# A change to a kernel

A Trainium2 kernel in raw Bass. Each change is traced through the code before it is run; then its result is given, and at the end why.

## The inputs

From the reference program:

~~~python
D_MODEL = 1024
BATCH = 1
SEQ = 512
DEPTH = 1
DEC_BATCH = 1
DEC_SEQ = 512
PAST_LEN = 128
HEAD_DIM = 64
MIX_WIDTH = D_MODEL
A_WIDTH = MIX_WIDTH // 2
B_WIDTH = MIX_WIDTH - A_WIDTH
A_HEADS = A_WIDTH // HEAD_DIM
A_KV_HEADS = A_HEADS // 4
A_GROUP = A_HEADS // A_KV_HEADS
B_HEADS = B_WIDTH // HEAD_DIM
Q_BLOCK = 128
GRID_W = 64
WIN_ROWS = 8
WIN_COLS = 16
ROPE_THETA = 10000.0
ROPE_AXIS_DIM = HEAD_DIM // 2
D_FF = 4 * D_MODEL
EPS = 1e-6
IN_COLS = A_WIDTH + 2 * A_KV_HEADS * HEAD_DIM + 3 * B_WIDTH
kernel_name = "hybrid_gqa_axialrope_natten_encoder"
_drawn_inputs = setup_inputs
def setup_inputs(seed: int = 0) -> dict:
    key = jax.random.key(seed)
    ks = jax.random.split(key, 16)
    f32 = jnp.float32
    def gain(k, shape):
        return (1.0 + 0.02 * jax.random.normal(k, shape)).astype(f32)
    def weight(k, shape, fan_in):
        return (jax.random.normal(k, shape) * fan_in ** -0.5).astype(f32)
    return {
        "x_prompt": jax.random.normal(ks[0], (BATCH, SEQ, D_MODEL), f32),
        "x_sample": jax.random.normal(ks[1], (DEC_BATCH, DEC_SEQ, D_MODEL), f32),
        "norm_attn_g": gain(ks[2], (DEPTH, D_MODEL)),
        "w_in": weight(ks[3], (DEPTH, D_MODEL, IN_COLS), D_MODEL),
        "q_norm_g": gain(ks[4], (DEPTH, HEAD_DIM)),
        "k_norm_g": gain(ks[5], (DEPTH, HEAD_DIM)),
        "nat_rel_bias": (0.1 * jax.random.normal(ks[6], (DEPTH, B_HEADS, 2 * WIN_ROWS - 1, 2 * WIN_COLS - 1))).astype(f32),
        "out_norm_a_g": gain(ks[7], (DEPTH, A_WIDTH)),
        "out_norm_b_g": gain(ks[8], (DEPTH, B_WIDTH)),
        "w_out": weight(ks[9], (DEPTH, MIX_WIDTH, D_MODEL), MIX_WIDTH),
        "norm_mlp_g": gain(ks[10], (DEPTH, D_MODEL)),
        "w_up": weight(ks[11], (DEPTH, D_MODEL, D_FF), D_MODEL),
        "w_down": weight(ks[12], (DEPTH, D_FF, D_MODEL), D_FF),
        "final_norm_g": gain(ks[13], (D_MODEL,)),
    }
def setup_inputs(seed=0):
    import zlib
    import numpy as np
    out = dict(_drawn_inputs(seed))
    spreads = {}
    factors = {'q_norm_g': 5.538,
     'k_norm_g': 4.674,
     'out_norm_a_g': 5.317,
     'out_norm_b_g': 5.513,
     'norm_mlp_g': 3.856,
     'final_norm_g': 2.729}
    for name, (base, spread) in spreads.items():
        noise = np.random.default_rng([zlib.crc32(name.encode()), seed]).standard_normal(out[name].shape)
        drawn = base * np.exp(spread * noise) if base else spread * noise
        out[name] = __import__('jax').numpy.asarray(drawn.astype(out[name].dtype))
    for name, factor in factors.items():
        out[name] = (out[name] * factor).astype(out[name].dtype)
    return out
~~~

## The kernel

This version passes the check below. Parts that the changes do not touch are left out, as marked.

~~~python
from contextlib import ExitStack
import numpy as np
import concourse.bass as bass
from concourse import mybir
F32 = mybir.dt.float32
F32R = mybir.dt.float32r
ALU = mybir.AluOpType
ACT = mybir.ActivationFunctionType
AX_X = mybir.AxisListType.X
P = 128
D = 1024
SEQ = 512
# ... lines 13 to 15 left out
TPB = NT // NB
DT = D // P
HD = 64
AH, KVH, BH = 8, 2, 8
GW, GH = 64, 8
# ... lines 21 to 26 left out
QA0, KA0, VA0 = 0, AH * HD, AH * HD + KVH * HD
# ... lines 28 to 33 left out
VW = HD + 1
BROW, BLEN, BPAD = 2 * WC - 1, 480, 7
NZ = 2 * WC - 1
KW = 256
# ... lines 38 to 40 left out
PC = 512
RAW_SLOTS = 4
W_SLOTS = 4
FC = 512
NCHUNK = FF // FC
FT = FC // P
# ... lines 47 to 53 left out
HD_SLOTS = 3
# ... lines 55 to 59 left out
A_BANKS, OB_BANK, PT_BANK, PREP_BANK, OA_BANK, B_BANK = (0, 1, 2), 3, 4, 5, 6, 7
# ... lines 61 to 87 left out
class Block:
    def __init__(self, what, weight, col0, width, seqs, banks, weave=None, weave_at=1):
        self.what, self.weight, self.col0, self.width = what, weight, col0, width
        self.seqs, self.banks = seqs, banks
        self.weave, self.weave_at = weave, weave_at
# ... lines 93 to 99 stand in the diff
    Block("kb", "w_in", KB0, 512, (0, 1), FM_BANKS),
    Block("vb", "w_in", VB0, 512, (1,), [4, 5, 6, 7]),
    Block("vb", "w_in", VB0, 512, (0,), [0, 1, 2, 3]),
] + [
    Block("out", "w_out", half * PC, PC, (b,), [(4 * (2 * b + half) + j) % OUT_BANKS for j in range(4)],
          {(0, 0): (1, 1), (1, 0): (2, 0)}.get((b, half)), 3 if b == 0 else 1)
    for b in range(NB) for half in range(2)
] + [
    Block("up", "w_up", 0, PC, (0,), [0, 1, 2, 3], (2, 1)),
    Block("up", "w_up", 0, PC, (1,), [4, 5, 6, 7]),
# ... lines 110 to 114 left out
S_CH = NCHUNK - 1
VERS = 7
PER_UP, PER_DOWN = DT, 2 * VERS
PER_CHUNK = PER_UP + PER_DOWN
LAST = PIECE_DOWN + S_CH * PER_CHUNK - PER_UP
W_USED_LAST = PIECE_DOWN + (S_CH - 1) * (PER_UP - 2)
UC = FC // 2
U_SLOT = {"A11": 0, "A12": 1, "S2": 2, "S1": 3, "S3": 4, "S4": 0, "A22": 1}
PRODUCTS = ["A11", "A12", "S2", "S1", "S3", "S4", "A22"]
POOL_LOW = ("S4", "A22")
def hi_order(c):
    return ("A11 A12 S2 S1 S3 S4 A22" if c == 0 else "A11 S3 A12 S2 S1 S4 A22").split()
def low_no(c, name, kt):
    names = POOL_LOW if name in POOL_LOW else [x for x in hi_order(c) if x not in POOL_LOW]
    return 2 * len(names) * c + 2 * list(names).index(name) + kt
def high_no(c, name, kt):
    return 2 * VERS * c + 2 * hi_order(c).index(name) + kt
def block_of(c, s):
    first, second = (s // 2) % 2, s // 4
    half, b = (first, second) if c == 0 else (second, first)
    return 2 * b + half, s % 2
# ... lines 136 to 139 left out
def down_piece(c, v, kt):
    return up_piece(c, PER_UP) + 2 * v + kt
DOWN_PIECES = {down_piece(c, v, kt) for c in range(S_CH) for v in range(VERS) for kt in range(2)}
def raw_no(n):
    if n < PIECE_DOWN:
        return n
    c, k = divmod(n - PIECE_DOWN + PER_UP, PER_CHUNK)
# ... lines 147 to 158 stand in the diff
    col, row = t // GH, t % GH
    half = HD // 4
    freqs = (10000.0 ** (-np.arange(half, dtype=np.float32) / np.float32(half))).astype(np.float32)
    cos = np.zeros((SEQ, 2, 2, half), np.float32)
    sin = np.zeros((SEQ, 2, 2, half), np.float32)
    for axis, pos in enumerate((row, col)):
# ... lines 165 to 179 left out
def encoder_program(nc, xs_in, w_in, bias_tab, w_gains, final_gain, qk_gains, w_out, w_up, w_down,
                    rope_c, mask_c, ident_c, ys_out):
    with ExitStack() as ctx:
        def sb(name, shape, dt=F32, where=ctx):
            return where.enter_context(nc.sbuf_tensor(name, shape, dt))
        def sem(name):
            return ctx.enter_context(nc.semaphore(name))
        ident = sb("ident", [P, P])
        space = ExitStack()
        b21_1 = sb("b21_1", [P, PC], F32, space)
        space.close()
        turnB = sb("turnB", [P, PTB_SLOTS, KW])
        space = ExitStack()
        k_lo1_1 = sb("k_lo1_1", [P, KVH, SEQ], F32R, space)
        space.close()
        space = ExitStack()
        b22 = sb("b22", [P, 2, PC], F32, space)
        space.close()
# ... lines 198 to 204 left out
        space = ExitStack()
# ... lines 206 to 209 left out
        space.close()
        w_raw = sb("w_raw", [P, RAW_SLOTS, PC])
        w_hi = sb("w_hi", [P, W_SLOTS, PC], F32R)
        w_lo = sb("w_lo", [P, W_SLOTS, PC], F32R)
        w_pad = sb("w_pad", [P, 24])
        space = ExitStack()
# ... lines 216 to 218 left out
        space.close()
        biasm = sb("biasm", [P, 3, BH, KW])
        space = ExitStack()
# ... lines 222 to 225 left out
        space.close()
        space = ExitStack()
        b12 = sb("b12", [P, 2, PC], F32, space)
        b21_0 = sb("b21_0", [P, PC], F32, space)
        space.close()
        rope = sb("rope", [P, 2, TPB, HD])
        qkg = sb("qkg", [P, 4, HD])
        tab = sb("tab", [P, 4, TPB, HD])
        hss = sb("hss", [P, NT, AH + KVH])
        space = ExitStack()
        rt = sb("rt", [P, 3, QKW], F32, space)
# ... lines 237 to 245 stand in the diff
        u_hi = sb("u_hi", [P, FT, TOK], F32R, space)
        u_lo = sb("u_lo", [P, FT, TOK], F32R, space)
        relu = sb("relu", [P, 2, PC], F32, space)
        sq = sb("sq", [P, 2, PC], F32, space)
        space.close()
        space = ExitStack()
        uv_hi = sb("uv_hi", [P, 5, 2, SEQ], F32R, space)
        uv_lo = sb("uv_lo", [P, 5, 2, SEQ], F32R, space)
        space.close()
        space = ExitStack()
        below_s3 = sb("below_s3", [P, 9, 2, SEQ], F32, space)
        s3 = sb("s3", [P, 2, SEQ], F32, space)
        space.close()
        pj = sb("pj", [P, NT, TMW])
        space = ExitStack()
        mask = sb("mask", [P, 3, NZ * GH], F32, space)
        bias_raw = sb("bias_raw", [P, BH, GH * NZ], F32, space)
        space.close()
        space = ExitStack()
        qkb_1 = sb("qkb_1", [P, 2 * BH * HD // P, SEQ], F32, space)
        qkb_0 = sb("qkb_0", [P, 2 * BH * HD // P, SEQ], F32, space)
        space.close()
        space = ExitStack()
        xr_low = sb("xr_low", [P, TPB, D], F32, space)
        turnA_1 = sb("turnA_1", [P, PTA_SLOTS, SEQ], F32, space)
        space.close()
        xr = sb("xr", [P, NT, D])
        space = ExitStack()
# ... lines 274 to 282 left out
        space.close()
        space = ExitStack()
# ... lines 285 to 290 left out
        ps = [ctx.enter_context(nc.psum_tensor(f"ps{i}", [P, PC], F32)) for i in range(8)]
# ... lines 292 to 314 left out
        lo_split = sem("lo_split")
        w_used = sem("w_used")
# ... lines 317 to 352 left out
        down_full = sem("down_full")
        relu_done = sem("relu_done")
        sq_done = sem("sq_done")
        s3_done = sem("s3_done")
        s12_done = sem("s12_done")
        s4_done = sem("s4_done")
# ... lines 359 to 367 stand in the diff
        block = ctx.enter_context(nc.Block())
        def over(ap, axis, n):
            shape = list(ap.shape)
# ... lines 371 to 375 left out
        def w_piece(n):
            blk, d = BLOCKS[n // DT], n % DT
            dram = {"w_in": w_in, "w_out": w_out, "w_up": w_up}[blk.weight]
            return dram[d * P:(d + 1) * P, blk.col0:blk.col0 + blk.width], blk.width
        def free_slot(eng, n):
            m = n - W_SLOTS
# ... lines 382 to 384 left out
            if m < PIECE_DOWN:
                eng.wait_ge(w_used, m + 1)
            elif c == S_CH:
                eng.wait_ge(w_used, W_USED_LAST + k + 1)
            elif k >= PER_UP:
                eng.wait_ge(down_full, full_down(c, (k - PER_UP) // 2, 3))
            elif k % 4 == 3:
                eng.wait_ge(up_full, full_up(c, k // 4 * 4 + 3))
            else:
                eng.wait_ge(w_used, PIECE_DOWN + (c - 1) * (PER_UP - 2) + k - k // 4 + 1)
# ... lines 395 to 399 left out
        def u_source(name, kt):
            if name == "S3":
                return s3[:, kt, :]
            return sqf[:, {"A11": 0, "S2": 0, "A12": 1, "S4": 1, "S1": 2, "A22": 3}[name], kt, :]
# ... lines 404 to 406 left out
        def wait_bank(eng, full_before, pos, nbanks, last_piece):
            if pos < nbanks - 1:
                eng.wait_ge(bank_full, full_before + (pos + 1))
            else:
                eng.wait_ge(w_used, last_piece + 1)
# ... lines 412 to 420 left out
        def _(sp):
            def load_x(t, dst, landed):
                sp.dma_start(dst, tok_rows(xs_in[t // TPB], t)).then_inc(landed, 16)
            def load_piece(n, src, width):
                raw = raw_no(n)
                if raw >= RAW_SLOTS:
# ... lines 427 to 429 left out
                    sp.wait_ge(lo_split, before + 1)
                dst = w_raw[:, raw % RAW_SLOTS, 0:width]
                if len(src.shape) == 3:
                    dst = dst.rearrange("p (k c) -> p k c", k=2)
                sp.dma_start(dst, src).then_inc(w_landed[raw % RAW_SLOTS], 16)
# ... lines 435 to 458 left out
            def load_stack(head):
# ... lines 460 to 464 left out
                for part, dst in enumerate((slice(0, HD), slice(HD, P))):
                    sp.dma_start(stk_at(head)[dst, 0, :].bitcast(F32), stg[rows, part, :].bitcast(F32)).then_inc(landed, 16)
                    sp.dma_start(stk_at(head)[dst, 1:3, :].bitcast(F32), stg[rows, 2:4, :].bitcast(F32)).then_inc(landed, 16)
# ... lines 468 to 485 left out
            sp.wait_ge(w_used, PIECE_OUT - DT)
# ... lines 487 to 490 left out
            sp.wait_ge(w_used, PIECE_OUT)
# ... lines 492 to 518 left out
            def load_b(c, n):
                r0, c0 = c * FC + (n // 2) * UC, (n % 2) * PC
                for kt in range(2):
                    dst = (b11[:, kt, :], b12[:, kt, :], (b21_0, b21_1)[kt][:, :], b22[:, kt, :])[n]
                    sp.dma_start(dst, w_down[r0 + kt * P:r0 + (kt + 1) * P, c0:c0 + PC]).then_inc(b_landed[n], 16)
# ... lines 524 to 528 left out
            def load_up(c, p):
                half, pp = p // 4, p % 4
# ... lines 531 to 533 left out
            for c in range(1, S_CH):
# ... lines 535 to 537 left out
                for n, v in ((0, 2), (1, 4), (3, 5), (2, 6)):
                    sp.wait_ge(lo_split, down_piece(c - 1, v, 1) + 1)
# ... lines 540 to 543 left out
            for k in range(DT + 2 * FT):
                if k == 4:
                    sp.wait_ge(lo_split, down_piece(S_CH - 1, 5, 1) + 1)
# ... lines 547 to 549 left out
                else:
                    half, kd = (k - DT) // FT, (k - DT) % FT
# ... lines 552 to 569 left out
        def norm_dst(m, t, c0, c1):
            dst = xn[:, t % 2, c0:c1]
# ... lines 572 to 593 left out
        def norm_bank(m, t, j):
            banks = NORM_BANKS[m, t // TPB]
# ... lines 596 to 598 left out
        def h_hi(k, b, c0, c1):
            return hT[b][:, 0, k, c0:c1]
        def h_lo(k, b, c0, c1):
# ... lines 602 to 627 left out
        def pe_norm(pe, m, t):
            e = m * NT + t
            nbanks = len(NORM_BANKS[m, t // TPB])
            pe.wait_ge(xn_ready, norm_no(m, t) + 1)
            if 2 * (t % TPB) >= nbanks:
                pe.wait_ge(hT_lo_ready, 2 * e - nbanks + 2)
            elif e % TPB == 0 and e:
                pe.wait_ge(hT_lo_ready, 2 * e)
            for j in range(2):
                for d in range(4):
                    last = nc.tensor.transpose(norm_bank(m, t, j)[:, d * P:(d + 1) * P],
                                               xn[:, t % 2, (4 * j + d) * P:(4 * j + d + 1) * P], ident[:, :])
                last.then_inc(xT_ready, 1)
# ... lines 641 to 648 left out
        def woven(blk, k, mine, lag):
            if blk.weave:
                m, b = blk.weave
                first = blk.weave_at
                if first + 1 <= k < first + 1 + TPB:
                    lag(m, b * TPB + k - first - 1)
                for i in range(TPB):
                    if k == (i if i < 2 else first - 1 + i):
                        mine(m, b * TPB + i)
# ... lines 658 to 670 left out
        def dve_split(dve, n, slot, width=PC, g=None):
# ... lines 672 to 677 left out
            ins.then_inc(lo_split, 1)
# ... lines 679 to 700 left out
        def a_bank(ev):
            return ps[A_BANKS[A_EVENT_NO[ev] % len(A_BANKS)]]
# ... lines 703 to 708 left out
        def _(pe):
# ... lines 710 to 713 left out
            def one_product(slot, k, last_k, kind, lhs, pos, bank, seqs, width=PC):
                lhs_hi, lhs_lo = lhs
                if kind == "tm":
                    t = seqs[0] * TPB + pos
                    at = (k, t // TPB, (t % TPB) * P, (t % TPB + 1) * P)
                    return three(ps[bank][:, 0:width], lhs_hi(*at), lhs_lo(*at), w_hi[:, slot, 0:width],
                                 w_lo[:, slot, 0:width], k == 0, k == last_k)
                j, b = (pos // 2, pos % 2) if len(seqs) == 2 else (pos, seqs[0])
                return three(ps[bank][:, :], w_hi[:, slot, j * P:(j + 1) * P], w_lo[:, slot, j * P:(j + 1) * P],
                             lhs_hi(k, b, 0, SEQ), lhs_lo(k, b, 0, SEQ), k == 0, k == last_k)
            def products(slot, k, last_k, kind, lhs, banks, seqs, bank_wait, width=PC):
                for pos, bank in enumerate(banks):
                    if k == 0:
                        bank_wait(pos, bank)
                    mm = one_product(slot, k, last_k, kind, lhs, pos, bank, seqs, width)
                    if pos == len(banks) - 1:
                        mm.then_inc(w_used, 1)
                    elif k == last_k:
                        mm.then_inc(bank_full, 1)
            def last_two_products(slot_of_piece, last_k, kind, lhs, banks, seqs):
                for pos, bank in enumerate(banks):
                    for k in (last_k - 1, last_k):
                        mm = one_product(slot_of_piece(k), k, last_k, kind, lhs, pos, bank, seqs)
                        if pos == len(banks) - 1:
                            mm.then_inc(w_used, 1)
                        elif k == last_k:
                            mm.then_inc(bank_full, 1)
            def run_block(i, bank_wait, also=None):
# ... lines 742 to 748 stand in the diff
                    if blk.weave and blk.weave_at <= k < blk.weave_at + TPB:
                        pe_norm(pe, blk.weave[0], blk.weave[1] * TPB + k - blk.weave_at)
                    if also:
                        also(k)
                if paired:
                    pe.wait_ge(lo_split, (i + 1) * DT)
# ... lines 755 to 762 stand in the diff
            def after_norm0(pos, bank):
# ... lines 764 to 769 stand in the diff
                return wait
            def after_fm(evacs):
                def wait(pos, bank):
# ... lines 773 to 788 left out
            def turn_prep(n):
# ... lines 790 to 795 left out
                for q in range(TPB):
                    last = nc.tensor.transpose(ps[prep_bank(n)][:, q * P:(q + 1) * P], pj[:, b * TPB + q, c0:c0 + P],
# ... lines 798 to 831 left out
            def score_b(n):
# ... lines 833 to 839 left out
                for part in (1, 2):
                    mm = nc.tensor.matmul(ps[B_BANK][:, 0:KW], stk_at(head)[:, 0, q * P:(q + 1) * P],
                                          stk_at(head)[:, part, k0:k0 + KW], start=(part == 1), stop=(part == 2))
                mm.then_inc(sB_done, 1)
# ... lines 844 to 853 left out
            def values_a(u):
# ... lines 855 to 859 left out
                for k in range(TPB):
                    mm = nc.tensor.matmul(ps[OA_BANK][:, q * VW:(q + 1) * VW],
                                          turn_slot(u - q + k)[:, q * P:(q + 1) * P],
                                          pj[:, b * TPB + k, c0:c0 + VW], start=(k == 0), stop=(k == TPB - 1))
                mm.then_inc(vA_done, 1)
            def values_b(n):
# ... lines 866 to 875 left out
                for k in range(nk):
# ... lines 877 to 880 left out
                    mm = nc.tensor.matmul(ps[OB_BANK][:, q * VW:(q + 1) * VW],
                                          turnB[:, n % PTB_SLOTS, k * P:(k + 1) * P], v, start=(k == 0),
                                          stop=(k == nk - 1))
                mm.then_inc(vB_done, 1)
# ... lines 885 to 912 left out
            def out_wait(i):
                def wait(pos, bank):
                    if i in (0, 2):
                        wait_turned(1, (i // 2) * TPB + pos)
                    if i == 0 and BLOCKS[N_PJ].banks[pos] == OB_BANK:
# ... lines 918 to 932 left out
            def up(c):
                for p in range(PER_UP):
                    n = up_piece(c, p)
# ... lines 936 to 942 stand in the diff
                            k = p % 4 * 2 + kt
                            mm = three(ps[s][:, :], up_part(w_hi, n % W_SLOTS, kt)[:, cols],
                                       up_part(w_lo, n % W_SLOTS, kt)[:, cols], h_hi(k, b, 0, SEQ), h_lo(k, b, 0, SEQ),
                                       k == 0, k == DT - 1)
                        if p % 4 == 3:
                            mm.then_inc(up_full, 1)
                        elif s % 4 == 3:
                            mm.then_inc(w_used, 1)
            def product(c, v, bank0, tile_wait, first, last):
                name = PRODUCTS[v]
                low = uv_lo_pool if name in POOL_LOW else uv_lo_ready
                pe.wait_ge(uv_hi_ready, high_no(c, name, 1) + 1)
                pe.wait_ge(low, low_no(c, name, 1) + 1)
                pe.wait_ge(lo_split, down_piece(c, v, 1) + 1)
                for t in range(TPB):
                    tile_wait(t)
                    for kt in range(2):
                        slot = down_piece(c, v, kt) % W_SLOTS
                        tok = slice(t * P, (t + 1) * P)
                        mm = three(ps[bank0 + t][:, :], uv_hi[:, U_SLOT[name], kt, tok], uv_lo[:, U_SLOT[name], kt, tok],
                                   w_hi[:, slot, :], w_lo[:, slot, :], first and kt == 0, last and kt == 1,
# ... lines 964 to 977 stand in the diff
                down_products(c)
# ... lines 979 to 985 stand in the diff
            pe.wait_ge(lo_split, LAST + DT)
            last_two_products(last_slot, DT - 1, "fm", (h_hi, h_lo), FM_BANKS, (0, 1))
            def after_relu(pos, bank):
# ... lines 989 to 992 left out
            for k in range(FT):
                pe.wait_ge(lo_split, LAST + DT + k + 1)
                pe.wait_ge(u_hi_ready, 2 * k + 2)
                pe.wait_ge(u_lo_ready, 2 * k + 2)
                products(last_slot(DT + k), k, FT - 1, "tm", (v_hi, v_lo), list(range(NT)), (0,), after_relu)
            for t in range(NT):
                pe.wait_ge(dve_evac, DVE1 + UP_DVE + t + 1)
                for k in range(FT):
                    if t == 0:
                        pe.wait_ge(lo_split, LAST + DT + FT + k + 1)
                    mm = one_product(last_slot(DT + FT + k), k, FT - 1, "tm", (v_hi, v_lo), t, t, (0,))
                    if t == NT - 1:
                        mm.then_inc(w_used, 1)
                    elif k == FT - 1:
                        mm.then_inc(bank_full, 1)
        @block.scalar
        def _(act):
            square = lambda m, t: act_square(act, m, t)
            hT_hi_of = lambda m, t: act_hT_hi(act, m, t)
            def take(i):
                blk = BLOCKS[i]
                for pos, bank in enumerate(blk.banks):
# ... lines 1015 to 1021 left out
                    wait_bank(act, FULL_BEFORE[i], pos, len(blk.banks), DT * (i + 1) - 1)
                    if blk.what in ("qb", "kb"):
                        ins = nc.scalar.mul(qkb[0][:, part, :], ps[bank][:, :], QSCALE if blk.what == "qb" else 1.0)
# ... lines 1025 to 1028 left out
            def down_high(c, v, kt):
# ... lines 1030 to 1035 left out
                nc.scalar.copy(w_hi[:, n % W_SLOTS, :], b_tile(v, kt)).then_inc(hi_split, 1)
            def up_high(c, p):
                n = up_piece(c, p)
                if c == S_CH:
                    act_split(act, n, n % W_SLOTS, PC, last_gain(p))
# ... lines 1041 to 1043 left out
                for kt in range(2):
                    k = p % 4 * 2 + kt
                    ins = nc.scalar.mul(up_part(w_hi, n % W_SLOTS, kt), up_part(w_raw, raw_no(n) % RAW_SLOTS, kt),
                                        w_gain[:, 2, k:k + 1])
                ins.then_inc(hi_split, 1)
            def squares(c, s0, s1):
                for s in range(s0, s1):
                    blk, kt = block_of(c, s)
                    if s == 0 and c:
                        act.wait_ge(uv_lo_ready, 10 * c)
# ... lines 1054 to 1059 left out
                    nc.scalar.activation(sqf[:, blk, kt, :], ps[s][:, :], ACT.Relu).then_inc(relu_done, 1)
                    act.wait_ge(relu_done, 8 * c + s + 1)
                    nc.scalar.activation(sqf[:, blk, kt, :], sqf[:, blk, kt, :], ACT.Square).then_inc(sq_done, 1)
            def u_high(c, name):
                for kt in range(2):
# ... lines 1065 to 1068 left out
                    elif name == "S4":
                        act.wait_ge(s4_done, 2 * c + kt + 1)
                    else:
                        act.wait_ge(s12_done, 4 * c + (2 if name == "S2" else 0) + kt + 1)
                    if kt == 0:
                        v = {"S4": 0, "A22": 1, "S2": 2, "S1": 3, "S3": 4, "A11": 5, "A12": 6}[name]
                        cv = c if name in POOL_LOW else c - 1
# ... lines 1076 to 1086 stand in the diff
                squares(c, 0, 4)
                u_high(c, "A11")
                up_high(c, 7)
                u_high(c, "S3")
                down_high(c, 0, 0)
                down_high(c, 0, 1)
                down_high(c, 1, 0)
                squares(c, 4, 8)
# ... lines 1095 to 1104 stand in the diff
                if c == 0:
                    u_high(c, "S3")
                down_high(c, 3, 0)
                down_high(c, 3, 1)
                u_high(c, "S4")
# ... lines 1110 to 1117 left out
            def hidden_relu(s, bank):
                if s >= 2:
                    act.wait_ge(sq_ready, s - 1)
                nc.scalar.activation(relu[:, s % 2, :], ps[bank][:, :], ACT.Relu).then_inc(act_evac, 1)
            def hidden_hi(s, j, b):
                act.wait_ge(sq_ready, s + 1)
                nc.scalar.copy(u_hi[:, j, b * SEQ:(b + 1) * SEQ], sq[:, s % 2, :]).then_inc(u_hi_ready, 1)
            def prep_high(n, part):
# ... lines 1126 to 1128 left out
                bank = ps[prep_bank(n)]
                if what == "K":
                    ins = nc.scalar.copy(k_hh[m][rows, part, :], bank[rows, :])
                else:
                    ins = nc.scalar.mul(q_hl[rows, m % PAIR_SLOTS, part, :], bank[rows, :], QSCALE)
                if part == 1:
                    ins.then_inc(prep_hi, 1)
            def run_blocks(i0, i1, at_end):
# ... lines 1137 to 1145 stand in the diff
                            act_split(act, n, n % W_SLOTS, width_of(n), piece_gain(n))
                        if n == HSUM_AT + NT // 2:
                            act.wait_ge(hstat, 2 * NT)
                            nc.scalar.activation(hss[:, :, :], hss[:, :, :], ACT.Sqrt, bias=eps[:, 0:1],
# ... lines 1150 to 1156 left out
            norm_alone(0, 0, square, hT_hi_of, lambda n: act_split(act, n, n % W_SLOTS, width_of(n), piece_gain(n)))
            def pj_end(i):
                if BLOCKS[i].what == "qb":
# ... lines 1160 to 1162 left out
            def exp_a(u):
# ... lines 1164 to 1166 left out
                if u == 0:
                    act.wait_ge(w_used, PIECE_OUT)
# ... lines 1169 to 1177 left out
            def copy_turned(n):
# ... lines 1179 to 1181 left out
                nc.scalar.copy(turnB[:, n % PTB_SLOTS, :], ps[PT_BANK][:, 0:KW]).then_inc(turnB_ready, 1)
# ... lines 1183 to 1189 left out
            def y_high(i):
                t, j = i // 2, i % 2
                act.wait_ge(xT_ready, 2 * NT + i + 1)
                nc.scalar.copy(hT_part(0, t, j),
                               ps[PREP_BANK][:, :].rearrange("p (d q) -> p d q", q=P)).then_inc(hT_hi_ready, 1)
# ... lines 1195 to 1240 left out
            for t in range(NT):
                act.wait_ge(dve_evac, MLP_DVE - 2 * NT + t + 1)
                if t == 0:
                    act.wait_ge(w_used, W_USED_LAST + DT)
# ... lines 1245 to 1255 left out
        def _(dve):
            norm = lambda m, t: dve_norm(dve, m, t)
            hT_lo_of = lambda m, t: dve_hT_lo(dve, m, t)
            def take(i):
                blk = BLOCKS[i]
                for pos, bank in enumerate(blk.banks):
# ... lines 1262 to 1268 left out
                    wait_bank(dve, FULL_BEFORE[i], pos, len(blk.banks), DT * (i + 1) - 1)
                    if blk.what in ("qb", "kb"):
                        ins = nc.vector.tensor_scalar(qkb[1][:, part, :], ps[bank][:, :],
                                                      QSCALE if blk.what == "qb" else 1.0, None, ALU.mult)
                    else:
                        ins = nc.vector.tensor_copy(evac_dst(blk, bank), ps[bank][:, 0:blk.width].rearrange(
                            "p (g c) -> p g c", c=2 * HD))
                    ins.then_inc(dve_evac, 1)
            def add_residual(full_before, pos, nbanks, last_piece, bank, t, half):
                wait_bank(dve, full_before, pos, nbanks, last_piece)
                nc.vector.tensor_tensor(xr[:, t, half * PC:(half + 1) * PC], ps[bank][:, :],
                                        xr[:, t, half * PC:(half + 1) * PC], ALU.add).then_inc(dve_evac, 1)
            def down_low(c, v, kt):
                n = down_piece(c, v, kt)
                dve.wait_ge(hi_split, n + 1)
                nc.vector.tensor_tensor(w_lo[:, n % W_SLOTS, :], b_tile(v, kt), w_hi[:, n % W_SLOTS, :].bitcast(F32),
                                        ALU.subtract).then_inc(lo_split, 1)
            def up_low(c, p):
                n = up_piece(c, p)
                if c == S_CH:
                    dve_split(dve, n, n % W_SLOTS, PC, last_gain(p))
                    return
                dve.wait_ge(hi_split, n + 1)
                for kt in range(2):
                    k = p % 4 * 2 + kt
                    ins = nc.vector.scalar_tensor_tensor(up_part(w_lo, n % W_SLOTS, kt),
                                                         up_part(w_raw, raw_no(n) % RAW_SLOTS, kt), w_gain[:, 2, k:k + 1],
                                                         up_part(w_hi, n % W_SLOTS, kt).bitcast(F32), ALU.mult,
                                                         ALU.subtract)
                ins.then_inc(lo_split, 1)
            def u_low(c, name):
                for kt in range(2):
                    dve.wait_ge(uv_hi_ready, high_no(c, name, kt) + 1)
                    nc.vector.tensor_tensor(uv_lo[:, U_SLOT[name], kt, :], u_source(name, kt),
                                            uv_hi[:, U_SLOT[name], kt, :].bitcast(F32), ALU.subtract).then_inc(uv_lo_ready, 1)
            def sum_s1(c, kt):
                dve.wait_ge(sq_done, max(square_no(c, 2, kt), square_no(c, 3, kt)) + 1)
                dve.wait_ge(s3_done, 2 * c + kt + 1)
                nc.vector.tensor_tensor(sqf[:, 2, kt, :], sqf[:, 2, kt, :], sqf[:, 3, kt, :], ALU.add).then_inc(s12_done, 1)
            def sum_s2(c, kt):
                dve.wait_ge(s12_done, 4 * c + kt + 1)
# ... lines 1310 to 1326 stand in the diff
                u_low(c, "A11")
                up_low(c, 7)
                u_low(c, "S3")
                down_low(c, 0, 0)
                down_low(c, 0, 1)
                down_low(c, 1, 0)
                sum_s1(c, 0)
                u_low(c, "A12")
                sum_s1(c, 1)
                down_low(c, 1, 1)
            def chunk_down(c):
# ... lines 1338 to 1372 stand in the diff
                if s >= 2:
                    dve.wait_ge(sq_ready, s - 1)
                nc.vector.tensor_scalar(relu[:, s % 2, :], ps[bank][:, :], 0.0, None, ALU.max).then_inc(dve_evac, 1)
# ... lines 1376 to 1386 left out
            def head_sums(t):
# ... lines 1388 to 1394 left out
                nc.vector.tensor_reduce(hss[:, t, :], rt[:, 0, :].rearrange("p (h d) -> p h d", d=HD), AX_X,
                                        ALU.add).then_inc(hstat, 1)
# ... lines 1397 to 1399 left out
            def prep_low(n, part):
# ... lines 1401 to 1404 left out
                bank = ps[prep_bank(n)]
# ... lines 1406 to 1413 left out
                if part == 1:
                    ins.then_inc(prep_lo, 1)
            def run_blocks(i0, i1, at_end):
# ... lines 1417 to 1425 stand in the diff
                            dve_split(dve, n, n % W_SLOTS, width_of(n), piece_gain(n))
                        if HSUM_AT <= n < HSUM_AT + NT // 2:
                            head_sums(2 * (n - HSUM_AT))
# ... lines 1429 to 1434 left out
            norm_alone(0, 0, norm, hT_lo_of, lambda n: dve_split(dve, n, n % W_SLOTS, width_of(n), piece_gain(n)))
            def pj_end(i):
                if BLOCKS[i].what == "qb":
# ... lines 1438 to 1444 left out
            def row_shift(head):
# ... lines 1446 to 1449 left out
                for half in range(2):
                    rows = slice(half * HD, (half + 1) * HD)
                    dst = q_hd[free, head % HD_SLOTS, :].rearrange("p (q c) -> p q c", c=P)
                    ins = nc.vector.tensor_tensor(dst[:, :, half * HD:(half + 1) * HD],
# ... lines 1454 to 1456 left out
            def bias_max(n):
# ... lines 1458 to 1463 left out
                nc.vector.tensor_tensor_reduce(
                    sB[:, n % SB_SLOTS, :], ps[B_BANK][:, 0:KW], biasm[:, B_VARIANT[q], h, :],
# ... lines 1466 to 1492 left out
            for s in range(NSLOT + 1):
# ... lines 1494 to 1511 left out
                if W_SPLIT + 1 <= s < W_SPLIT + 1 + W_SLOTS:
                    n = PIECE_OUT + s - W_SPLIT - 1
                    dve_split(dve, n, n % W_SLOTS, PC, piece_gain(n))
            def out_end(i):
                o = i - N_PJ
                dve.wait_ge(xr_landed[o // 2], 16 * TPB)
                for pos, bank in enumerate(BLOCKS[i].banks):
                    add_residual(FULL_BEFORE[i], pos, 4, DT * (i + 1) - 1, bank, (o // 2) * TPB + pos, o % 2)
            run_blocks(N_PJ, N_PJ + N_OUT, out_end)
            def up0_end(i):
                if i == N_PJ + N_OUT:
                    u_low(0, "A11")
                    u_low(0, "A12")
# ... lines 1525 to 1528 left out
            for c in range(S_CH):
# ... lines 1530 to 1532 left out
            def last_split(k0, k1):
                for k in range(k0, k1):
                    dve_split(dve, LAST + k, (LAST + k) % W_SLOTS, PC, last_gain(k))
            last_split(W_SLOTS, DT + W_SLOTS - 2)
# ... lines 1537 to 1542 left out
                hidden_square(s)
                if s >= 1:
                    hidden_lo(s - 1, (s - 1) // 2, (s - 1) % 2)
            hidden_lo(7, 3, 1)
# ... lines 1547 to 1553 stand in the diff
            dve.wait_ge(sumsq, SQ0[3] + NT)
            nc.vector.tensor_scalar(half_ms[:, :], stat[:, 3, :, 0], 1.0 / D, EPS, ALU.mult,
                                    ALU.add).then_inc(half_ready, 1)
            for t in range(NT + 1):
# ... lines 1558 to 1567 left out
        def _(pool):
# ... lines 1569 to 1579 left out
            for v, (w0, z0, n) in enumerate(B_VALID):
                for h in range(BH):
                    fwd = bias_raw[:, h, ::-1].rearrange("p (k z) -> p z k", z=NZ)
                    last = nc.gpsimd.tensor_tensor(
                        biasm[:, v, h, w0 * GH:(w0 + n) * GH].rearrange("p (z k) -> p z k", k=GH),
                        fwd[:, z0:z0 + n, :],
                        mask[:, v, z0 * GH:(z0 + n) * GH].rearrange("p (z k) -> p z k", k=GH), ALU.add)
            last.then_inc(bias_ready, 1)
            for a in range(4):
                last = nc.gpsimd.tensor_tensor(tab[:, a, :, :], rope[:, a % 2, :, :], over(qkg[:, a, :], 1, TPB),
# ... lines 1590 to 1595 left out
            for t in range(NT):
# ... lines 1597 to 1602 left out
                for a, h0, h1 in ((0, 0, AH), (2, AH, AH + KVH)):
# ... lines 1604 to 1606 left out
                    last = nc.gpsimd.tensor_tensor(c, own, over(tab[:, a, q, :], 1, nh), ALU.mult)
# ... lines 1608 to 1610 left out
                    for y in range(2):
                        last = nc.gpsimd.tensor_tensor(out[:, :, :, y, :], halves[:, :, :, 1 - y, :],
# ... lines 1613 to 1616 left out
                nc.gpsimd.tensor_tensor(pj[:, t, 0:TKA].rearrange("p (h g d) -> p g h d", g=2, d=HD),
                                        rt[:, 1, 0:TKA].rearrange(pair, g=2, d=HD),
                                        rt[:, 2, 0:TKA].rearrange(pair, g=2, d=HD), ALU.add).then_inc(rope_done, 1)
# ... lines 1620 to 1635 left out
            pool.wait_ge(w_used, PIECE_OUT - DT)
# ... lines 1637 to 1646 left out
            def sum_t(c):
                for n in (0, 1, 3):
                    pool.wait_ge(b_landed[n], 32 * (c + 1))
                if c:
                    pool.wait_ge(lo_split, down_piece(c - 1, 3, 1) + 1)
# ... lines 1652 to 1656 left out
            def sum_t2(c):
                for kt in range(2):
                    pool.wait_ge(lo_split, down_piece(c, 0, kt) + 1)
                    pool.wait_ge(t_done, 8 * c + 2 + kt + 1)
                    nc.gpsimd.tensor_tensor(b11[:, kt, :], b12[:, kt, :], b11[:, kt, :], ALU.add).then_inc(t_done, 1)
            def sum_t4(c):
                pool.wait_ge(b_landed[2], 32 * (c + 1))
                for kt in range(2):
                    pool.wait_ge(lo_split, down_piece(c, 1, kt) + 1)
# ... lines 1666 to 1668 left out
            def sum_s3(c):
                for kt in range(2):
                    pool.wait_ge(sq_done, max(square_no(c, 0, kt), square_no(c, 2, kt)) + 1)
                    if c:
                        pool.wait_ge(down_full, full_down(c - 1, 4, 3))
                    nc.gpsimd.tensor_tensor(s3[:, kt, :], sqf[:, 0, kt, :], sqf[:, 2, kt, :],
                                            ALU.subtract).then_inc(s3_done, 1)
            def sum_s4(c):
                for kt in range(2):
                    pool.wait_ge(s12_done, 4 * c + 2 + kt + 1)
                    pool.wait_ge(uv_lo_ready, low_no(c, "A12", kt) + 1)
                    nc.gpsimd.tensor_tensor(sqf[:, 1, kt, :], sqf[:, 1, kt, :], sqf[:, 0, kt, :],
                                            ALU.subtract).then_inc(s4_done, 1)
            def u_low(c, name):
                for kt in range(2):
# ... lines 1684 to 1693 stand in the diff
                    sum_s3(c)
# ... lines 1695 to 1709 stand in the diff
                for t in range(NT):
                    pool.wait_ge(dve_evac, MLP_DVE - (2 - half) * NT + t + 1)
                    cols = slice(half * PC, (half + 1) * PC)
                    nc.gpsimd.tensor_tensor(yo[:, t, cols], xr[:, t, cols], gain[:, cols], ALU.mult).then_inc(xg_ready, 1)
def kernel(**inputs):
# ... lines 1715 to 1723 left out
    w = {n: dram(n, np.asarray(inputs[n])[0]) for n in ("w_in", "w_out", "w_up", "w_down")}
# ... lines 1725 to 1736 left out
    encoder_program(nc, x, w["w_in"], dram("bias_tab", bias), dram("w_gains", w_gains), dram("final_gain", final_gain), dram("qk_gains", qk_gains),
# ... lines 1738 to 1741 left out
~~~

## The check

Each version is built for the chip and then run in the instruction-level simulator with its race detector on. The run must end, and the outputs must be finite and agree with the reference within bounds. A version can fail by a data race, a semaphore race, a deadlock, NaN or inf, wrong values, a read of memory that it has not written, or a refusal by the build. The simulator fills memory that was never written with NaN and refuses most reads of bytes that still belong to an earlier tile.

## Change 1, to the kernel above

~~~diff
--- before.py
+++ after.py
@@ -93,7 +93,7 @@
 FM_BANKS = [4 * b + j for j in range(4) for b in range(NB)]
 OUT_BANKS = 6
 BLOCKS = [
-    Block("qa", "w_in", QA0, 512, (0,), [0, 1, 2, 3], (0, 1)),
+    Block("qa", "w_in", QA0, 512, (0,), [0, 1, 2, 3], (0, 1), 3),
     Block("qa", "w_in", QA0, 512, (1,), [4, 5, 6, 7]),
     Block("kv", "w_in", KA0, 256, (0, 1), list(range(8))),
     Block("qb", "w_in", QB0, 512, (0, 1), FM_BANKS),
@@ -147,12 +147,17 @@
     return PIECE_DOWN + (c - 1) * PER_UP + k
 def full_up(c, s):
     return 8 * (c - 1) + s + 1
+def add_no(c, v, t):
+    return TPB * (VERS * c + v) + t
+def bank_added(c, bank):
+    return add_no(c, 6 if bank < 4 else 5, bank % 4) + 1
 def full_down(c, v, t):
     return 4 * (VERS * c + v) + t + 1
 FULL_BEFORE = [sum(len(x.banks) - 1 for x in BLOCKS[:i]) for i in range(len(BLOCKS) + 1)]
 FULL_DOWN = FULL_BEFORE[-1]
 NORM_BANKS = {(0, 0): [4, 5, 6, 7], (0, 1): [4, 5, 6, 7], (1, 0): [0, 1, 2, 3], (1, 1): [6, 7],
               (2, 0): [6, 7], (2, 1): [6, 7]}
+FIRST_WAVE = TPB
 HSUM_AT = 3 * DT + 4 + 1
 def shape_constants():
     t = np.arange(SEQ)
@@ -237,9 +242,6 @@
         space.close()
         space = ExitStack()
         stg = sb("stg", [P, 4, SEQ], F32R, space)
-        space.close()
-        space = ExitStack()
-        p1 = sb("p1", [P, TPB, PC], F32, space)
         space.close()
         xn = sb("xn", [P, 2, D])
         space = ExitStack()
@@ -359,9 +361,7 @@
         uv_hi_ready = sem("uv_hi_ready")
         uv_lo_ready = sem("uv_lo_ready")
         uv_lo_pool = sem("uv_lo_pool")
-        p1_ready = sem("p1_ready")
         c_added = sem("c_added")
-        u_added = sem("u_added")
         u_hi_ready = sem("u_hi_ready")
         u_lo_ready = sem("u_lo_ready")
         xo_ready = sem("xo_ready")
@@ -742,7 +742,7 @@
                 blk = BLOCKS[i]
                 kind = "fm" if blk.what in ("qb", "kb", "up") else "tm"
                 paired = blk.what == "up" and blk.weave is None
-                for k in range(DT - 2 if paired else DT):
+                for k in range(FIRST_WAVE if i == 0 else 0, DT - 2 if paired else DT):
                     n = i * DT + k
                     pe.wait_ge(lo_split, n + 1)
                     products(n % W_SLOTS, k, DT - 1, kind, (h_hi, h_lo), blk.banks, blk.seqs, bank_wait, blk.width)
@@ -755,8 +755,6 @@
                     last_two_products(lambda k: (i * DT + k) % W_SLOTS, DT - 1, kind, (h_hi, h_lo), blk.banks,
                                       blk.seqs)
             pe.wait_ge(const_landed, 16)
-            for t in range(TPB):
-                pe_norm(pe, 0, t)
             def wait_turned(m, t):
                 pe.wait_ge(hT_hi_ready, 2 * (m * NT + t + 1))
                 pe.wait_ge(hT_lo_ready, 2 * (m * NT + t + 1))
@@ -764,6 +762,24 @@
                 wait_turned(0, bank)
                 if bank == TPB:
                     wait_turned(0, NT - 1)
+            def first_products(t, k):
+                return one_product(k % W_SLOTS, k, DT - 1, "tm", (h_hi, h_lo), t, BLOCKS[0].banks[t], (0,))
+            pe_norm(pe, 0, 0)
+            for i in range(TPB):
+                if i + 1 < TPB:
+                    pe_norm(pe, 0, i + 1)
+                wait_turned(0, i)
+                for k in range(i + 1):
+                    if k == i:
+                        pe.wait_ge(lo_split, i + 1)
+                    mm = first_products(i, k)
+                    if i == TPB - 1 and k < i:
+                        mm.then_inc(w_used, 1)
+                for t in range(i):
+                    mm = first_products(t, i)
+                if i == TPB - 1:
+                    mm.then_inc(w_used, 1)
+            pe_norm(pe, 0, TPB)
             def after_tm(evacs):
                 def wait(pos, bank):
                     pe.wait_ge(dve_evac if bank % 2 else act_evac, evacs + bank // 2 + 1)
@@ -936,7 +952,7 @@
                     pe.wait_ge(lo_split, n + 1)
                     for s in range(p // 4 * 4, p // 4 * 4 + 4):
                         if p % 4 == 0:
-                            pe.wait_ge(c_added, 24 * (c - 1) + 16 + s + 1)
+                            pe.wait_ge(c_added, bank_added(c - 1, s))
                         jj, b = s % 2, s % 4 // 2
                         cols = slice(jj * P, (jj + 1) * P)
                         for kt in range(2):
@@ -964,14 +980,15 @@
                                    not first)
                     mm.then_inc(down_full, 1)
             def down_products(c):
-                a0 = 24 * c
+                def added(v):
+                    return lambda t: pe.wait_ge(c_added, add_no(c, v, t) + 1)
                 product(c, 0, 0, lambda t: pe.wait_ge(relu_done, 8 * c + t + 1), True, True)
-                product(c, 1, 0, lambda t: pe.wait_ge(p1_ready, 4 * c + t + 1), False, True)
-                product(c, 2, 4, lambda t: pe.wait_ge(relu_done, 8 * c + 4 + t + 1), True, True)
-                product(c, 3, 0, lambda t: pe.wait_ge(c_added, a0 + t + 1), True, True)
-                product(c, 4, 4, lambda t: pe.wait_ge(c_added, a0 + 4 + t + 1), True, True)
-                product(c, 5, 0, lambda t: pe.wait_ge(c_added, a0 + 8 + t + 1), False, True)
-                product(c, 6, 4, lambda t: pe.wait_ge(c_added, a0 + 12 + t + 1), False, True)
+                product(c, 1, 4, lambda t: pe.wait_ge(relu_done, 8 * c + 4 + t + 1), True, True)
+                product(c, 2, 0, added(0), False, True)
+                product(c, 3, 4, added(1), True, True)
+                product(c, 4, 0, added(2), False, True)
+                product(c, 5, 4, added(3), False, True)
+                product(c, 6, 0, added(4), False, True)
             for c in range(S_CH):
                 if c:
                     up(c)
@@ -979,7 +996,7 @@
             def last_slot(k):
                 return (LAST + k) % W_SLOTS
             def last_up_wait(pos, bank):
-                pe.wait_ge(c_added, 24 * (S_CH - 1) + 16 + bank + 1)
+                pe.wait_ge(c_added, bank_added(S_CH - 1, bank))
             for k in range(DT - 2):
                 pe.wait_ge(lo_split, LAST + k + 1)
                 products(last_slot(k), k, DT - 1, "fm", (h_hi, h_lo), FM_BANKS, (0, 1), last_up_wait)
@@ -1076,11 +1093,6 @@
                         if cv >= 0:
                             act.wait_ge(down_full, full_down(cv, v, 3))
                     nc.scalar.copy(uv_hi[:, U_SLOT[name], kt, :], u_source(name, kt)).then_inc(uv_hi_ready, 1)
-            def copy_p1(c, t):
-                act.wait_ge(down_full, full_down(c, 0, t))
-                if c:
-                    act.wait_ge(u_added, 12 * (c - 1) + 8 + t + 1)
-                nc.scalar.copy(p1[:, t, :], ps[t][:, :]).then_inc(p1_ready, 1)
             def chunk_up(c):
                 for p in range(4, 7):
                     up_high(c, p)
@@ -1095,10 +1107,7 @@
                 u_high(c, "A12")
                 down_high(c, 1, 1)
             def chunk_down(c):
-                for t in range(3):
-                    copy_p1(c, t)
                 u_high(c, "S2")
-                copy_p1(c, 3)
                 down_high(c, 2, 0)
                 down_high(c, 2, 1)
                 u_high(c, "S1")
@@ -1137,9 +1146,12 @@
                 for i in range(i0, i1):
                     for k in range(DT):
                         n = i * DT + k + W_SLOTS
+                        if i == 0:
+                            woven(BLOCKS[i], k, square, hT_hi_of)
                         if k == DT - 1:
                             at_end(i)
-                        woven(BLOCKS[i], k, square, hT_hi_of)
+                        if i:
+                            woven(BLOCKS[i], k, square, hT_hi_of)
                         if n >= PIECE_DOWN:
                             down_high(0, (n - PIECE_DOWN) // 2, n % 2)
                         elif i != N_PJ - 1 or n < PIECE_OUT:
@@ -1310,17 +1322,14 @@
                 dve.wait_ge(uv_hi_ready, high_no(c, "A11", kt) + 1)
                 nc.vector.tensor_tensor(sqf[:, 0, kt, :], sqf[:, 2, kt, :], sqf[:, 0, kt, :],
                                         ALU.subtract).then_inc(s12_done, 1)
-            def add_x(c, v, t, row, half, bank):
-                dve.wait_ge(down_full, full_down(c, v, t))
-                dst = xr[:, row, half * PC:(half + 1) * PC]
-                nc.vector.tensor_tensor(dst, ps[bank][:, :], dst, ALU.add).then_inc(c_added, 1)
-            def add_u(c, v, t):
-                dve.wait_ge(down_full, full_down(c, v, t))
-                if v == 2:
-                    dve.wait_ge(p1_ready, 4 * c + t + 1)
-                else:
-                    dve.wait_ge(u_added, 12 * c + 2 * t + 2)
-                nc.vector.tensor_tensor(p1[:, t, :], ps[4 + t][:, :], p1[:, t, :], ALU.add).then_inc(c_added, 1)
+            def add_x(c, v):
+                b, half = ((0, 0), (0, 0), (0, 1), (1, 1), (1, 1), (0, 1), (1, 0))[v]
+                for t in range(TPB):
+                    dve.wait_ge(down_full, full_down(c, v, t))
+                    if v in (1, 4):
+                        dve.wait_ge(c_added, add_no(c, v - 1, t) + 1)
+                    dst = xr[:, b * TPB + t, half * PC:(half + 1) * PC]
+                    nc.vector.tensor_tensor(dst, ps[v % 2 * 4 + t][:, :], dst, ALU.add).then_inc(c_added, 1)
             def chunk_up(c):
                 for p in range(4, 7):
                     up_low(c, p)
@@ -1338,35 +1347,20 @@
                 sum_s2(c, 0)
                 sum_s2(c, 1)
                 u_low(c, "S2")
+                add_x(c, 0)
                 down_low(c, 2, 0)
                 down_low(c, 2, 1)
-                for t in range(TPB):
-                    add_x(c, 1, t, t, 0, t)
+                add_x(c, 1)
                 u_low(c, "S1")
                 if c == 0:
                     u_low(c, "S3")
-                down_low(c, 3, 0)
-                down_low(c, 3, 1)
-                for t in range(TPB):
-                    add_u(c, 2, t)
-                down_low(c, 4, 0)
-                down_low(c, 4, 1)
-                for t in range(TPB):
-                    if t == 0 and c:
-                        dve.wait_ge(u_added, 12 * c)
-                    add_x(c, 3, t, TPB + t, 1, t)
-                down_low(c, 5, 0)
-                down_low(c, 5, 1)
-                for t in range(TPB):
-                    add_u(c, 4, t)
-                down_low(c, 6, 0)
-                down_low(c, 6, 1)
-                for t in range(TPB):
-                    add_x(c, 5, t, t, 1, t)
+                for v in (3, 4, 5, 6):
+                    down_low(c, v, 0)
+                    down_low(c, v, 1)
+                    add_x(c, v - 1)
                 up_low(c + 1, 0)
                 up_low(c + 1, 1)
-                for t in range(TPB):
-                    add_x(c, 6, t, TPB + t, 0, 4 + t)
+                add_x(c, 6)
                 up_low(c + 1, 2)
                 up_low(c + 1, 3)
             def hidden_relu(s, bank, dve_done):
@@ -1417,9 +1411,12 @@
                 for i in range(i0, i1):
                     for k in range(DT):
                         n = i * DT + k + W_SLOTS
+                        if i == 0:
+                            woven(BLOCKS[i], k, norm, hT_lo_of)
                         if k == DT - 1:
                             at_end(i)
-                        woven(BLOCKS[i], k, norm, hT_lo_of)
+                        if i:
+                            woven(BLOCKS[i], k, norm, hT_lo_of)
                         if n >= PIECE_DOWN:
                             down_low(0, (n - PIECE_DOWN) // 2, n % 2)
                         elif i != N_PJ - 1 or n < PIECE_OUT:
@@ -1547,7 +1544,6 @@
             dve.wait_ge(u_lo_ready, 8)
             full = FULL_DOWN + NT - 1
             last_split(DT + W_SLOTS - 2, DT + FT + W_SLOTS - 1)
-            dve.wait_ge(u_added, 12 * S_CH)
             for t in range(NT):
                 add_residual(full, t, NT, W_USED_LAST + DT + FT - 1, t, t, 0)
             last_split(DT + FT + W_SLOTS - 1, DT + 2 * FT)
@@ -1684,10 +1680,6 @@
                     pool.wait_ge(uv_hi_ready, high_no(c, name, kt) + 1)
                     nc.gpsimd.tensor_tensor(uv_lo[:, U_SLOT[name], kt, :], u_source(name, kt),
                                             uv_hi[:, U_SLOT[name], kt, :].bitcast(F32), ALU.subtract).then_inc(uv_lo_pool, 1)
-            def add_u(c, t, row, half, added):
-                pool.wait_ge(c_added, 24 * c + added + t + 1)
-                dst = xr[:, row, half * PC:(half + 1) * PC]
-                nc.gpsimd.tensor_tensor(dst, dst, p1[:, t, :], ALU.add).then_inc(u_added, 1)
             for c in range(S_CH):
                 sum_t(c)
                 if c:
@@ -1695,15 +1687,14 @@
                 sum_t2(c)
                 if c == 0:
                     sum_s3(c)
+                pool.wait_ge(uv_lo_ready, low_no(c, "S2", 1) + 1)
+                sum_s4(c)
+                pool.wait_ge(lo_split, down_piece(c, 2, 1) + 1)
+                u_low(c, "S4")
+                pool.wait_ge(lo_split, down_piece(c, 3, 1) + 1)
                 sum_t4(c)
-                sum_s4(c)
-                u_low(c, "S4")
-                for t in range(TPB):
-                    add_u(c, t, t, 1, 4)
-                    add_u(c, t, TPB + t, 0, 4)
+                pool.wait_ge(lo_split, down_piece(c, 4, 1) + 1)
                 u_low(c, "A22")
-                for t in range(TPB):
-                    add_u(c, t, TPB + t, 1, 12)
             pool.wait_ge(gain_landed, 32)
             pool.wait_ge(w_used, W_USED_LAST + DT)
             for half in range(2):
~~~

### Trace

1. Hunks in order.
 - Block 0: `weave_at` goes from 1 to 3.
 - New `add_no`, `bank_added` and `FIRST_WAVE = TPB`.
 - Buffer `p1` and semaphores `p1_ready`, `u_added` go.
 - PE: block 0 starts at k=4; pieces 0 to 3 run in a new interleaved wave with the transposes, which increments `w_used`.
 - PE `up`, `last_up_wait` and `down_products`: new banks and new `c_added` targets.
 - ACT: `copy_p1` goes. ACT and DVE: for i=0 `woven` precedes `at_end`.
 - DVE: a new `add_x` replaces the old pair.
 - Pool: `add_u` goes; `sum_t4`, `sum_s4`, `u_low` are reordered behind extra waits.

2. Space. `p1` sat in a stack opened and closed before `xn`, so it overlaid what follows. Removing it moves no other tile. Its 8 KiB equals `xn` in size. The printed uses of `p1`, `p1_ready` and `u_added` are all removed. This closes.

3. Wave coverage, with TPB=4. i=0 does (t0,k0). i=1 does t1 with k0,k1, then t0 with k1. i=2 does t2 with k0..k2, then t0,t1 with k2. i=3 does t3 with k0..k3, then t0..t2 with k3. All 16 pairs occur once, each t in rising k, so `k == 0` opens each bank first. `lo_split` ≥ i+1 is awaited before the first use of piece i.

4. Does `w_used` free a slot early? At i=3, k=0,1,2 increment after t3's product; t0..t2 used those pieces before. Piece 3 increments after t2,k3, its last use. The count is 4, as `free_slot` and DT*(i+1)-1 expect. The Trainium skill's TensorE page says matmuls complete in program order, so one increment covers the earlier ones. At k=7 `products` still gives three `bank_full` and one `w_used`.

5. Norm schedule. The explicit `pe_norm(pe, 0, TPB)` is t4; with `weave_at` 3 the loop at k=4,5,6 does t5,t6,t7. On ACT and DVE, `woven` does mine(4), mine(5) at k=0,1, then lag(4)+mine(6) at k=4, lag(5)+mine(7) at k=5, lag(6) at k=6, lag(7) at k=7. Can these block each other?
 - Splits n=4..7 at k=0..3 need `w_used` 1..4, all from the wave.
 - PE k=4 needs `lo_split` 5, from DVE k=0. t6 needs `hT_lo_ready` 10, which lag(4) gives; t7 needs 12, which lag(5) gives.
 - DVE split 8 at k=4 needs `w_used` 5, PE's k=4. Split 10 needs 7, PE's k=6. lag(7) at k=7 needs only `pe_norm` t7 at PE k=6.
 No cycle.

6. Inside the wave PE waits for `lo_split` 1 before `pe_norm` t2. If `norm_alone` issued lag(2) before split(0) it would block. Its body is left out; it takes the split as a callback beside `mine` and `lag`. The printed lines show no such order. Transposes use banks 4 to 7, wave products 0 to 3, so they share no bank. Block 1 in banks 4 to 7 still goes through `after_norm0`, where bank 4 waits for tile 7.

7. The algebra. With P1=A11, P2=A12, P6=S2, P5=S1, P7=S3, P3=S4, P4=A22 products, the old code gave C11=P1+P2, C12=U2+P5+P3, C21=U2+P7+P4, C22=U2+P7+P5, with U2=P1+P6. New:
 - v0 in banks 0-3: P1 added to (0,0).
 - v1 in 4-7: P2 added to (0,0).
 - v2 on 0-3: U2 added to (0,1).
 - v3 fresh in 4-7: P5 added to (1,1).
 - v4 on 0-3: U2+P7 added to (1,1).
 - v5 on 4-7: P5+P3 added to (0,1).
 - v6 on 0-3: U2+P7+P4 added to (1,0).
 All four match. `first` is False exactly for v2, v4, v5, v6, and no other matmul opens those banks between. The PSUM page allows a synchronised mid-group read, and engine reads do not touch the written bits.

8. Bank conflicts. DVE reads `ps[v % 2 * 4 + t]` after `down_full` for (v,t). PE returns to that bank at v+2 behind `added(v)`: v2 on added(0) up to v6 on added(4). v1 now opens banks 4-7 behind `relu_done` 8c+4+t+1. `add_no(c,v,t)` = 28c+4v+t matches DVE order 0..6. `up` uses v6's add for s<4 and v5's for s≥4, the last user of each; for c=1, s=0 the value is 25, s=4 gives 21. `last_up_wait` is the same with c=6.

9. Same-engine read-after-write on `xr`. The Vector page says queue order does not suffice. v1 waits on add v0, v4 on add v3, both explicit. v5 rewrites v2's (0,1): v4's wait at t=3 needs every v3 add done, after every v2 add. v2 of chunk c+1 follows v5 of chunk c: v1's wait at c+1 is past it. v3 after the previous v4, v0 after the previous v1 and v6 after the previous v6 close likewise. The removed final `u_added` wait: DVE's `add_residual` waits on PE's `bank_full`, and PE waited on all `bank_added` of the last chunk.

10. Progress across a chunk. DVE add_x(0) needs v0 only. down_low(3) needs v1's slots, down_low(4) v2's, and add_x(v-1) follows each down_low(v). PE v4 needs added(2), issued before down_low(4). up_low(c+1,0) needs v5; up_low(c+1,2) comes after add_x(6). No cycle.

11. Pool waits. S2 low comes before add_x(0) on DVE. `lo_split` of v2, v3, v4 depends on T1 to T3, made by `sum_t` and `sum_t2` earlier on Pool, not on T4; v4's also depends on S4, through ACT's `u_high(c, "S4")`, and `sum_s4` stands earlier on Pool too. `sum_t4` behind v3 feeds v6 only; S4 feeds v5 and A22 feeds v6. `t_done` order is unchanged.

12. Does later `sum_t4` read b11 after SP reloads it behind v2's `lo_split`? The reload's remaining lines are left out. The earlier `sum_t4` waited only on v1's split and likewise had nothing printed placing it before v2's, so the order must come from an unprinted wait; a `t_done` count there still holds. Squares of c+1 overwrite `sqf` only after `up_full`, behind PE's v6, which waits for A22 low.

13. No fault follows from the printed lines. The riskiest new access is the DVE read and re-accumulation of banks 0-3 over v0, v2, v4, v6, closed by `c_added` through `added(v)`. Residual risk lies in `norm_alone` and the b11 reload. The forecast is a pass.

Verdict before the run: it passes the check (chance of passing: 84 in 100).

### Result

The version passed the check.

## Why change 1 passed

A near version failed with a data race:

~~~text
RaceCondition: Single-core race (core 0)
READ(xr) without proper synchronization with prior op WRITE(xr) which is DVE instruction #573, but this READ is only synchronized with DVE instructions through #570.
Prior Instruction I-10659 : DVE TensorTensor wait:S[down_full]>=1 out=[dt.float32@xr_set:[[8192, 128], [1, 512]]] in=[dt.float32@ps0_set:[[512, 128], [1, 512]], dt.float32@xr_set:[[8192, 128], [1, 512]]] op=AluOpType.add  update:S[c_added]++1
Current Instruction I-10671 : DVE TensorTensor wait:S[down_full]>=5 out=[dt.float32@xr_set:[[8192, 128], [1, 512]]] in=[dt.float32@ps4_set:[[512, 128], [1, 512]], dt.float32@xr_set:[[8192, 128], [1, 512]]] op=AluOpType.add  update:S[c_added]++1
~~~

From that version to this one:

~~~diff
--- before.py
+++ after.py
@@ -1327,4 +1327,6 @@
                 for t in range(TPB):
                     dve.wait_ge(down_full, full_down(c, v, t))
+                    if v in (1, 4):
+                        dve.wait_ge(c_added, add_no(c, v - 1, t) + 1)
                     dst = xr[:, b * TPB + t, half * PC:(half + 1) * PC]
                     nc.vector.tensor_tensor(dst, ps[v % 2 * 4 + t][:, :], dst, ALU.add).then_inc(c_added, 1)
~~~

The version passed. The weakest place is `xr`: products 0 and 1 now both add into block (0,0), and 3 and 4 into (1,1), where the old kernel summed A11 and A12 in PSUM and added to (0,0) once per chunk, with one `add_x` call per tile.

Both adds of a pair run on the Vector queue. PE's per-tile wait for product 1 is `relu_done`, because it opens banks 4 to 7 fresh, and the other waits in `product` are for its operands, so `down_full` says nothing about product 0's add. The near version's message shows this: the prior op waits `down_full>=1` (`full_down(0,0,0)`) and reads ps0; the current one waits `down_full>=5` (`full_down(0,1,0)`) and reads ps4; both touch `xr`. The differing lines, `if v in (1, 4):` with `dve.wait_ge(c_added, add_no(c, v - 1, t) + 1)`, make product 1's add at t=0 wait for `c_added>=1`. Later `add_x` rewrites of a block are covered by these same waits, since counts are cumulative: v4's at t=3 in chunk 0 needs 16, which includes all v2 adds that v5 rewrites.

The deciding rule, that same-engine order does not make a read-after-write safe, is on the skill's VectorE page and in the message. That page also measured one intervening DVE op as removing staleness; five lie between this pair, and the near version was not run on a chip, so harm there is not shown.

The trace in hindsight. The forecast was right, and step 9 decided it: it lists the rewrites of `xr` among the `add_x` calls and names the waits at v1 and v4. Recounted, `add_no` is 28c+4v+t, and `bank_added` gives 25 and 21, as stated. One false wording: step 12 says "waited only on v1's split", but `sum_t4` also has `pool.wait_ge(b_landed[2], 32 * (c + 1))`. Steps 6, 11 and 12 rested partly on left-out lines: the body of `norm_alone`, `b_tile`, and the end of `sum_t4` with the reload of `b11`. The pass settles those doubts for the simulator. Step 13 named the PSUM re-accumulation as riskiest, while the near version failed in `xr`.

To carry over. When partial sums move from PSUM into repeated Vector adds on one SBUF tile, list every pair of adds to the same bytes and find a semaphore wait or an explicit drain between them; a wait on the matmul's completion orders the second add against the first only if PE had waited for the first add, directly or through other engines, by the time it issued that matmul.
